# A change to a kernel

A Trainium2 kernel in raw Bass. Each change is traced through the code before it is run; then its result is given, and at the end why.

## The inputs

From the reference program:

~~~python
D_MODEL = 2048
BATCH = 1
SEQ = 256
DEPTH = 2
HEAD_DIM = 128
MIX_WIDTH = 2048
Q_BLOCK = 128
ROPE_THETA = 10000.0
EPS = 1e-6
MASKED = -1e30
FORCED = 1e9
NSA_HEADS = 8
NSA_KV_GROUPS = 2
NSA_CMP_LEN = 32
NSA_CMP_STRIDE = 16
NSA_CMP_HIDDEN = 256
NSA_SEL_LEN = 64
NSA_SEL_TOPN = 16
NSA_WINDOW = 512
DIFF_HEADS = 4
DIFF_QK_DIM = 64
DIFF_V_DIM = 128
DSA_HEADS = 12
DSA_KV_HEADS = 4
IDX_HEADS = 16
IDX_DIM = 64
DSA_TOPK_MAX = 256
MEM_HEADS = 4
MEM_LEN = 256
EVEN_SPLITS = (
    NSA_HEADS * HEAD_DIM,
    6 * NSA_KV_GROUPS * HEAD_DIM,
    NSA_HEADS * 3,
    NSA_HEADS * HEAD_DIM,
    DIFF_HEADS * 2 * DIFF_QK_DIM,
    DIFF_HEADS * 2 * DIFF_QK_DIM,
    DIFF_HEADS * DIFF_V_DIM,
    DIFF_HEADS * DIFF_V_DIM,
    MEM_HEADS * HEAD_DIM,
    MEM_HEADS * HEAD_DIM,
)
EVEN_IN = sum(EVEN_SPLITS)
ODD_IN = sum(ODD_SPLITS)
DEPTH_2 = 1
POOL_WIDTH = 1024
POOL_WINDOWS = (2, 4, 8, 16)
POOL_GROUPS = len(POOL_WINDOWS)
POOL_GROUP = POOL_WIDTH // POOL_GROUPS
def setup_inputs(seed=0):
    out = dict(first_inputs(seed))
    for name, value in second_inputs(seed + 1).items():
        if name != "x":
            out[name + "_2"] = value
    return out
def setup_inputs(seed=0):
    import zlib
    import numpy as np
    out = dict(_drawn_inputs(seed))
    spreads = {}
    factors = {'norm_gain': 3.049,
     'mem_norm_gain': 8.0,
     'mem_qk_gain': 8.0,
     'nsa_qk_gain': 8.0,
     'diff_qk_gain': 5.539,
     'diff_lambda': 7.103,
     'diff_subln_gain': 6.381,
     'dsa_qk_gain': 8.0,
     'g_mix_2': 4.806,
     'g_cross_2': 8.0,
     'g_mem_2': 8.0,
     'g_ffn_2': 64.0,
     'g_final_2': 7.839}
    for name, (base, spread) in spreads.items():
        noise = np.random.default_rng([zlib.crc32(name.encode()), seed]).standard_normal(out[name].shape)
        drawn = base * np.exp(spread * noise) if base else spread * noise
        out[name] = __import__('jax').numpy.asarray(drawn.astype(out[name].dtype))
    for name, factor in factors.items():
        out[name] = (out[name] * factor).astype(out[name].dtype)
    return out
~~~

## The kernel

This version passes the check below. Parts that the changes do not touch are left out, as marked.

~~~python
import math
from contextlib import ExitStack
import concourse.bass as bass
from concourse import mybir
import numpy as np
F32 = mybir.dt.float32
F32R = mybir.dt.float32r
BF16 = mybir.dt.bfloat16
I32 = mybir.dt.int32
U32 = mybir.dt.uint32
ALU = mybir.AluOpType
ACT = mybir.ActivationFunctionType
AX = mybir.AxisListType.X
P = 128
D = 2048
S = 256
NT = S // P
KC = D // P
# ... lines 19 to 22 left out
RAW = 4
COLS = 512
STEP_GZ, STEP_CI = 352, 368
N_CMP, CMP_STRIDE, CMP_LEN, CMP_HID = 15, 16, 32, 256
# ... lines 27 to 75 left out
def build_in(nc, A, out, ctx):
    def sb(name, shape, dt=F32):
        return ctx.enter_context(nc.sbuf_tensor(name, shape, dt))
    def sem(name):
        return ctx.enter_context(nc.semaphore(name))
    ps = ctx.enter_context(nc.psum_tensor("ps", [P, 8, 512], F32))
    sb("to_2048", [P, 480])
    x = sb("x", [P, NT, D])
    hT = sb("hT", [P, KC, 2, S], F32R)
    hT_hi, hT_lo = hT[:, :, 0], hT[:, :, 1]
    raw = sb("raw", [P, RAW, 2048])
    w_hi = sb("w_hi", [P, 2, 2048], F32R)
    w_lo = sb("w_lo", [P, 2, 2048], F32R)
# ... lines 89 to 96 left out
    gains = sb("gains", [P, 7, KC])
    small = sb("small", [P, 256])
    def W(off, *shape):
        n = int(np.prod(shape))
        assert off + n <= WORK, (off, shape)
        v = work[:, off:off + n]
        if len(shape) == 2:
            v = v.rearrange("p (a b) -> p a b", a=shape[0])
        elif len(shape) == 3:
            v = v.rearrange("p (a b c) -> p a b c", a=shape[0], b=shape[1])
        return v
# ... lines 108 to 110 left out
    item_used = sem("item_used")
# ... lines 112 to 137 left out
    o_used = sem("o_used")
    rel_ready = sem("rel_ready")
    relu_done = sem("relu_done")
    rel_used = sem("rel_used")
    const_in = sem("const_in")
    mem_in = sem("mem_in")
    mem_half = sem("mem_half")
    late_in = sem("late_in")
    bank_done = sem("bank_done")
    quarter_sq = sem("quarter_sq")
# ... lines 148 to 153 stand in the diff
    x_in = sem("x_in")
    fin_in = sem("fin_in")
    fin_sum = sem("fin_sum")
    fin_var = sem("fin_var")
    fin_sd = sem("fin_sd")
    dve_out = sem("dve_out")
    mix_hi = sem("mix_hi")
    mix_ready = sem("mix_ready")
    mix_lo = sem("mix_lo")
    gelu_done = sem("gelu_done")
# ... lines 164 to 187 left out
    class Gemm:
        def __init__(self, w, c0, c1, dst, step=COLS, order=(0, 1, 2, 3)):
# ... lines 190 to 195 left out
            for c in range(c0, c1, step):
# ... lines 197 to 199 left out
                for j in order if c == c0 else range(4):
                    at = 4 * KC // 4 * P * c + j * P * 4 * n
                    items.append(Item(w[at:at + P * 4 * n].rearrange("(p x) -> p x", p=P), (4, n)))
    class OutGemm:
        def __init__(self, w, parts, columns):
# ... lines 205 to 208 left out
            for j, c, _, _ in self.steps[0] + self.steps[1]:
                at = 4 * KC // 4 * P * COLS * c + j * P * 4 * COLS
# ... lines 211 to 280 left out
    QTR = 32
    PARTS = E1 // QTR
# ... lines 283 to 287 left out
    u_first = [n_static + QTR * order.index(("U", q)) for q in range(PARTS)]
    v_first = [n_static + QTR * order.index(("V", q)) for q in range(PARTS)]
    HALVED, HLOOPS = PARTS - 2, QTR // RAW // 2
    c_first = [QTR * (q + (q > HALVED)) for q in range(PARTS)]
    turn_counts = [(0, 0)]
    class Turn:
        def __init__(self, blocks, split=False, dve_only=False):
            self.first, self.blocks, self.split = len(turn_counts) - 1, blocks, split
            for b, (_, outs) in enumerate(blocks):
# ... lines 297 to 300 left out
                elif (self.first + b) % 2 == 0 and not dve_only:
# ... lines 302 to 311 left out
    def row_turn(src, gain, quarters=(0, 1, 2, 3), shift=0):
        blocks = []
        for k in [4 * q + e for q in quarters for e in (0, 2)]:
            blocks.append(([src[:, t, (k + i - shift) * P:(k + i - shift + 1) * P] for i in range(2) for t in range(NT)],
                           [(hT_hi[:, k + i], hT_lo[:, k + i], (i * S, (i + 1) * S),
# ... lines 317 to 442 left out
    CTS = [W(QTR * S * q, QTR, S) for q in range(2)]
    E1T = W(19936, S)
    E2T = W(20192, S)
    GT = W(20448, S)
    IOTA = W(20704, P)
    def WB(off, *shape):
        return W(off, int(np.prod(shape)) // 2).bitcast(BF16)
    hot_r = WB(16384, 2, TG, P).rearrange("p (b t r) -> p b t r", b=2, t=TG)
    hot_e = WB(17408, 2, TG, QTR).rearrange("p (b t e) -> p b t e", b=2, t=TG)
    hot_g = WB(17664, 2, 3, TG, QTR).rearrange("p (b n t e) -> p b n t e", b=2, n=3, t=TG)
# ... lines 453 to 458 stand in the diff
    V16 = W(12288, NT, 16, 16)
    I16F = W(12800, NT, 16, 16)
    CAND = W(13312, 8, 256)
    SC16 = W(15360, NT, 8, 16)
    CI16F = W(15616, NT, 8, 16)
    OTHER = 18432
    PICK = W(8192, 8, 256)
    KEYS = W(16128, NT, 3, P)
    SKN = W(16896, 2, P)
    MXK = W(16896, NT, 8)
# ... lines 469 to 484 left out
    def _(sp):
# ... lines 486 to 503 left out
        for n, (what, q) in enumerate(order):
            base, src = n_static + QTR * n, uu if what == "U" else vv
            if (what, q) == ("V", HALVED):
                for k in range(2):
                    with sp.Fori(0, HLOOPS) as i:
                        for s in range(RAW):
                            sp.wait_ge(lo_done, 4 * i + (base + 16 * k + s - RAW + 1))
                            rows = src[bass.ds(8 * i + (q * QTR + 2 * s), 2)][:, :, 1024 * (1 - k):1024 * (2 - k)]
# ... lines 512 to 514 left out
            with sp.Fori(0, QTR // RAW) as i:
                for s in range(RAW):
                    sp.wait_ge(lo_done, 4 * i + (base + s - RAW + 1))
                    sp.dma_start(raw[:, s], src[bass.ds(4 * i + (q * QTR + s), 1)].rearrange("a p c -> p (a c)")
# ... lines 519 to 533 left out
    class Steps:
# ... lines 535 to 546 left out
        def arrive(self):
            self.phase += 1
            self.eng.drain().then_inc(over, 1)
        def wait_all(self):
            self.eng.wait_ge(over, 3 * self.phase)
        def begin(self, g):
            self.slot, self.base = -1, g if isinstance(g, int) else 4 * g.first
# ... lines 554 to 560 left out
        def pair_at(self, slot):
            self.pairs += 1
            self.eng.drain().then_inc(both, 1)
            yield from self.until(slot)
            self.eng.wait_ge(both, 2 * self.pairs)
        def pair(self):
            self.pairs += 1
            self.eng.drain().then_inc(both, 1)
            self.eng.wait_ge(both, 2 * self.pairs)
        def hand(self):
            self.eng.drain().then_inc(handed, 1)
# ... lines 572 to 583 left out
    def _(pe):
# ... lines 585 to 608 left out
        def gemm(g, side=None, turned=None, turning=None):
            n_full = sum(w == g.step for w in g.widths)
            def group(i, q, width, turned=None, turning=None, order=(0, 1, 2, 3)):
                par = (g.first + q) % 2
                for j in range(4):
# ... lines 614 to 617 left out
                    for k in range(4):
                        c = 4 * order[j] + k
                        for t in range(NT):
                            o = ps[:, 2 * par + t, 0:width]
                            hi, lo = hT_hi[:, c, t * P:(t + 1) * P], hT_lo[:, c, t * P:(t + 1) * P]
                            wh = w_hi[:, j % 2, k * width:(k + 1) * width]
                            wl = w_lo[:, j % 2, k * width:(k + 1) * width]
                            pe.matmul(o, hi, wh, start=(j + k == 0), stop=False)
                            pe.matmul(o, hi, wl, start=False, stop=False)
                            mm = pe.matmul(o, lo, wh, start=False, stop=(j == 3 and k == 3))
                    mm.then_inc(item_used, 1)
# ... lines 629 to 634 left out
            def emptied(i):
                if not isinstance(i, int) or g.dve0 + i - 1 > 0:
# ... lines 637 to 640 left out
            if pairs:
# ... lines 642 to 647 left out
                with pe.Fori(first, pairs) as r:
# ... lines 649 to 655 left out
        def out_part(g, p, rows=None, ahead=0, turning=None, side=None):
# ... lines 657 to 660 left out
            for m, (j, c, begins, ends) in enumerate(steps):
# ... lines 662 to 670 left out
                for k in range(4):
                    for t in range(NT):
                        o = ps[:, 2 * ((g.first + n_sum) % 2) + t, :]
                        hi, lo = hT_hi[:, 4 * j + k, t * P:(t + 1) * P], hT_lo[:, 4 * j + k, t * P:(t + 1) * P]
                        wh, wl = w_hi[:, n % 2, k * COLS:(k + 1) * COLS], w_lo[:, n % 2, k * COLS:(k + 1) * COLS]
                        pe.matmul(o, hi, wh, start=begins and k == 0, stop=False)
                        pe.matmul(o, hi, wl, start=False, stop=False)
                        mm = pe.matmul(o, lo, wh, start=False, stop=ends and k == 3)
                mm.then_inc(item_used, 1)
# ... lines 680 to 703 left out
        def scores(n):
# ... lines 705 to 708 left out
            for i in range(2):
                o = ps[:, u["bank"], i * w:(i + 1) * w]
                if u["mask"] is not None:
                    pe.matmul(o, identb[:], u["mask"][:, u["tile"], 0:w], start=(i == 0), stop=False,
                              skip_group_check=True)
                    mm = pe.matmul(o, u["q"][i], u["k"][i][:, 0:w], start=False, stop=True, skip_group_check=True)
                else:
                    mm = pe.matmul(o, u["q"][i], u["k"][i][:, 0:w], start=(i == 0), stop=True,
                                   skip_group_check=True)
# ... lines 718 to 788 left out
        def cmp_gemm(side):
            for j in range(2):
                pe.wait_ge(evac_act, cmp_act0 - 1 + j)
                pe.wait_ge(evac_dve, cmp_dve0 - 1 + j)
                for q in range(4):
# ... lines 794 to 796 left out
                    for l in range(8):
                        o = ps[0:32, 2 * ((cmp_first + j) % 2), 0:CMP_HID]
                        hi, lo = c_hi[:, q % 2, l * 32:l * 32 + 32], c_lo[:, q % 2, l * 32:l * 32 + 32]
                        wh = w_hi[:, n % 2, l * CMP_HID:(l + 1) * CMP_HID]
                        wl = w_lo[:, n % 2, l * CMP_HID:(l + 1) * CMP_HID]
                        first, last = q + l == 0, q == 3 and l == 7
                        pe.matmul(o, hi, wh, start=first, stop=False)
                        pe.matmul(o, hi, wl, start=False, stop=False)
                        mm = pe.matmul(o, lo, wh, start=False, stop=last)
                    mm.then_inc(item_used, 1)
                    st.side(side, n)
        def first_side():
# ... lines 809 to 826 left out
            for j in range(2):
                for g in range(2):
                    for c in range(2):
                        mm = pe.matmul(ps[0:N_CMP, 7, (2 * j + g) * P:(2 * j + g + 1) * P],
                                       CHT[:, j, c, g * 16:g * 16 + N_CMP], W2[:, j, c], start=(c == 0), stop=(c == 1),
                                       skip_group_check=True)
# ... lines 833 to 841 left out
        def compressed(r):
            if r == 0:
                for t in range(NT):
                    for h in range(8):
                        mm = pe.matmul(ps[:, 2, t * P + h * 16:t * P + h * 16 + N_CMP], AQT[:, h, t * P:(t + 1) * P],
                                       KCT[:, h // 4, 0:N_CMP], start=(t + h == 0), stop=True, skip_group_check=True)
# ... lines 848 to 886 left out
        def index_side():
# ... lines 888 to 895 left out
            for v in range(16):
# ... lines 897 to 899 left out
                for i in range(2):
                    mm = pe.matmul(ps[:, 4 + v % 2, i * S:(i + 1) * S], IQT[:, b, t * P:(t + 1) * P], IKZ[:, i],
                                   start=(i == 0), stop=True, skip_group_check=True)
# ... lines 903 to 973 left out
        for j in range(4):
            n = 4 * co_first + j
            pe.wait_ge(lo_done, n + 1)
            for t in range(NT):
# ... lines 978 to 980 left out
                for k in range(4):
                    hi, lo = hT_hi[:, k, t * P:(t + 1) * P], hT_lo[:, k, t * P:(t + 1) * P]
                    wh, wl = w_hi[:, n % 2, k * 512:(k + 1) * 512], w_lo[:, n % 2, k * 512:(k + 1) * 512]
                    pe.matmul(o, hi, wh, start=(k == 0), stop=False)
                    pe.matmul(o, hi, wl, start=False, stop=False)
                    mm = pe.matmul(o, lo, wh, start=False, stop=(k == 3))
            mm.then_inc(item_used, 1)
# ... lines 988 to 1008 left out
        for g in range(4):
# ... lines 1010 to 1012 left out
            for j in range(4):
# ... lines 1014 to 1017 left out
                for k in range(4):
                    for c in range(4):
# ... lines 1020 to 1024 left out
                        pe.matmul(o, w_hi[:, n % 2, a:a + P], hT_hi[:, kc], start=first, stop=False,
                                  skip_group_check=True)
                        pe.matmul(o, w_hi[:, n % 2, a:a + P], hT_lo[:, kc], start=False, stop=False,
                                  skip_group_check=True)
                        mm = pe.matmul(o, w_lo[:, n % 2, a:a + P], hT_hi[:, kc], start=False, stop=last,
                                       skip_group_check=True)
                mm.then_inc(item_used, 1)
                if g == 0 and j < 2:
                    scaled_pair(j + 2)
                if g == 0 and j == 2:
                    turn(plan["sk"])
                if j == 2 and g > 0:
                    key_scores(g - 1)
        key_scores(3)
        st.meet()
        def activations(i, s, q):
# ... lines 1041 to 1063 stand in the diff
            b = s % 2
            pe.wait_ge(rows_ready, 4 * i + n)
            pe.wait_ge(hot_ready, 4 * i + n)
            pe.wait_ge(gate_used, 4 * i + n)
            for k in range(TG):
                o = ps[:, bank + b, k * QTR:(k + 1) * QTR]
                for n in range(3):
                    mm = pe.matmul(o, hot_r[:, b, k], hot_g[:, b, n, k], start=n == 0, stop=n == 2)
            mm.then_inc(gate_ready, 1)
        def outputs(i, s, q, first, last):
# ... lines 1074 to 1076 left out
            for b in range(8):
# ... lines 1078 to 1080 left out
                wh, wl = w_hi[:, s % 2, n * 512:(n + 1) * 512], w_lo[:, s % 2, n * 512:(n + 1) * 512]
                pe.matmul(o, ch, wh, start=first and b in fresh, stop=False, skip_group_check=True)
                pe.matmul(o, ch, wl, start=False, stop=False, skip_group_check=True)
                mm = pe.matmul(o, cl, wh, start=False,
                               stop=last and (q == PARTS - 1 or b < 4), skip_group_check=True)
                if last and b < 7:
                    mm.then_inc(bank_done, 1)
            mm.then_inc(item_used, 1)
        def half_outputs(i, s, k, first=False):
            pe.wait_ge(lo_done, 4 * i + (v_first[HALVED] + 16 * k + s + 1))
            for j in range(2):
# ... lines 1092 to 1096 left out
                for t in (1, 0):
                    if first and k == 1 and j + t == 0:
                        pe.wait_ge(gate_used, STEPS * (PARTS - 1) + 16 + 2)
                    for m in range(2):
# ... lines 1101 to 1103 left out
                        wh, wl = w_hi[:, s % 2, a:a + 512], w_lo[:, s % 2, a:a + 512]
                        pe.matmul(o, ch, wh, start=first and j == 0 and t == 0, stop=False, skip_group_check=True)
                        pe.matmul(o, ch, wl, start=False, stop=False, skip_group_check=True)
                        mm = pe.matmul(o, cl, wh, start=False, stop=False, skip_group_check=True)
                mm.then_inc(item_used if j else c_used, 1)
        LOOPS = QTR // RAW
        with pe.Fori(0, LOOPS) as i:
# ... lines 1111 to 1114 left out
        pe.drain().then_inc(gate_ready, 2)
        with pe.Fori(0, LOOPS) as i:
# ... lines 1117 to 1120 left out
        for q in range(PARTS):
            if q == HALVED:
                for k in range(2):
                    for s in range(RAW):
                        half_outputs(0, s, k, s == 0)
                    with pe.Fori(1, HLOOPS) as i:
# ... lines 1127 to 1131 left out
            with pe.Fori(1, LOOPS - 1) as i:
                for s in range(RAW):
                    outputs(i, s, q, False, False)
            for s in range(RAW):
                outputs(LOOPS - 1, s, q, False, s == RAW - 1)
            if q < HALVED:
                pe.wait_ge(flushed, 4 * q + 2)
                with pe.Fori(0, LOOPS) as i:
# ... lines 1140 to 1169 left out
    def _(act):
# ... lines 1171 to 1179 left out
        def split(q, s, size):
            if not isinstance(q, int) or 4 * q + s >= 2:
                act.wait_ge(item_used, 4 * q + (s - 1))
            act.wait_ge(landed[s], 16 * q + 16)
            act.activation(w_hi[:, s % 2, 0:size], raw[:, s, 0:size], ACT.Copy).then_inc(hi_done, 1)
# ... lines 1185 to 1201 left out
        def gemm(g, side=None, turned=None, turning=None, rows=None):
            def evac(i):
                if g.adds:
                    return
                act.wait_ge(item_used, 4 * (g.first + i) + 4)
                par, w = (g.first + i) % 2, g.widths[i]
                dst = g.dst[1 + i][:, 0, 0:w] if isinstance(g.dst, tuple) else g.dst[:, 0, i * g.step:i * g.step + w]
                act.wait_ge(norm_r, norms[0])
                act.activation(dst, ps[:, 2 * par, 0:w], ACT.Copy, scale=sm(NR)).then_inc(evac_act, 1)
# ... lines 1211 to 1249 left out
        def turn_steps(T):
            for b, (srcs, outs) in enumerate(T.blocks):
                n = T.first + b
                if T.split:
                    act.wait_ge(turn_ready, n + 1)
                    for hi, lo, (c0, c1), gain in outs:
                        act.activation(hi, ps[:, 4 + n % 4, c0:c1], ACT.Copy,
                                       scale=1.0 if gain is None else gain).then_inc(turn_act, 1)
                elif n % 2 == 0:
                    act.wait_ge(turn_ready, n + 1)
                    for dst, (r0, r1), (c0, c1), scale in outs:
# ... lines 1261 to 1263 left out
                        act.activation(dst, src, ACT.Copy, scale=scale or 1.0).then_inc(turn_act, 1)
# ... lines 1265 to 1269 left out
        def attend_steps(T):
            N = len(T.units)
            lag = 2 if T.aside and T.rework else 1
            for r in range(N + lag):
# ... lines 1274 to 1284 left out
                if r >= lag:
# ... lines 1286 to 1292 left out
                    act.activation(PTB[:, n % 2, 0:m], ps[:, pt, 0:m * P].rearrange("p (m q) -> p m q", m=m),
                                   ACT.Copy).then_inc(pt_ready, 1)
# ... lines 1295 to 1372 left out
        def block(m):
            if m >= 2:
                act.wait_ge(item_used, 4 * cmp_first + m - 1)
            act.activation(c_hi[:, m % 2], WINDOWS[:, m // 4, m % 4 * S:(m % 4 + 1) * S], ACT.Copy).then_inc(blk_hi, 1)
# ... lines 1377 to 1469 left out
        def compressed(r):
# ... lines 1471 to 1473 left out
            if r == 6:
                act.wait_ge(comp_mm, 2)
                act.activation(PCT, ps[:, 3, 0:2 * P].rearrange("p (t k) -> p t k", t=NT), ACT.Copy
# ... lines 1477 to 1484 left out
        def pool_side():
# ... lines 1486 to 1493 left out
            for b in range(2):
                act.activation(MIXT[:, 2 * b:2 * b + 2], ps[:, 4 + b, :].rearrange("p (a t) -> p a t", a=2), ACT.Copy)
# ... lines 1496 to 1502 left out
        def index_side():
# ... lines 1504 to 1513 left out
            for v in range(16):
# ... lines 1515 to 1523 left out
                elif v % 2 == 1:
# ... lines 1525 to 1550 left out
        act.activation(sm(144), sm(145), ACT.Copy)
# ... lines 1552 to 1567 left out
        def hidden(j):
            act.wait_ge(item_used, 4 * cmp_first + 4 * j + 4)
# ... lines 1570 to 1615 left out
        for c in range(8):
            act.wait_ge(mix_ready, c // 2 + 1)
            act.activation(hT_hi[:, c], ps[:, 4 + c // 2, (c % 2) * S:(c % 2 + 1) * S], ACT.Copy,
# ... lines 1619 to 1657 left out
        def scale_rows(q):
            act.activation(Y[:, 0, q * 512:(q + 1) * 512], x[:, 0, q * 512:(q + 1) * 512], ACT.Copy, scale=sm(NR)
# ... lines 1660 to 1666 left out
        def pq_evac(g):
            act.wait_ge(item_used, 4 * (pq_first + g) + 4)
            act.activation(PQT[:, 4 * g:4 * g + 2], ps[:, 2 * (g % 2), :].rearrange("p (a t) -> p a t", a=2),
                           ACT.Copy).then_inc(evac_act, 1)
        def take_scores(g):
            act.wait_ge(key_ready, 2 * g + 1)
            act.activation(SC[:, 0, 4 * g:4 * g + 4], ps[:, 4 + 2 * g % 4, :].rearrange("p (a t) -> p a t", a=4),
                           ACT.Copy).then_inc(key_act, 1)
        for g in range(4):
            for j in range(4):
                ahead(4 * (pq_first + g) + j, g == 3 and j == 3)
                if g + j == 0:
                    turn_pair("x4")
                if g == 0 and j == 2:
                    turn(plan["sk"])
                if j == 1 and g > 0:
                    pq_evac(g - 1)
                if j == 2 and g > 0:
                    take_scores(g - 1)
        pq_evac(3)
        take_scores(3)
        act.drain().then_inc(gelu_done, 2)
        st.meet()
        def activate(i, s, q):
            c = CTS[q % 2][:, bass.ds(4 * i + s, 1)].rearrange("p a t -> p (a t)")
            if q > 0:
                act.wait_ge(sums_done, 4 * i + ((q - 1) * QTR + s + 3))
# ... lines 1694 to 1704 stand in the diff
            for s in range(RAW):
                if q == 0 and s == RAW - 2:
                    st.pair()
                    act.activation(SC16, SC16, ACT.Exp)
                if s < RAW - 1 or q == 0:
                    u_split(LOOPS - 1, s, q)
# ... lines 1711 to 1716 stand in the diff
            act.activation(c_hi[:, s % 2], CTS[q % 2][:, bass.ds(4 * i + s, 1)].rearrange("p a t -> p (a t)"),
                           ACT.Copy).then_inc(c_hi_done, 1)
        LOOPS = QTR // RAW
        settle()
        u_part(0)
        turn(plan["keys"])
        st.pair()
        u_part(1)
        st.meet()
        def half_high(i, s, k, j):
            if j == 0:
                act.wait_ge(c_used, 4 * i + (16 * k + s))
            elif not isinstance(i, int) or 16 * k + 4 * i + s > 0:
                act.wait_ge(item_used, 4 * i + (v_first[HALVED] + 16 * k + s))
            act.activation(c_hi[:, j], CTS[HALVED % 2][:, bass.ds(8 * i + (2 * s + j), 1)].rearrange("p a t -> p (a t)"),
                           ACT.Copy).then_inc(c_hi_done, 1)
        def half_step(i, s, k, end=False):
# ... lines 1734 to 1737 left out
            elif k == 0:
                half_high(0, 0, 1, 0)
        for q in range(PARTS):
# ... lines 1741 to 1745 left out
            if q == HALVED:
                half_high(0, 0, 0, 0)
                for k in range(2):
                    with act.Fori(0, HLOOPS - 1) as i:
# ... lines 1750 to 1754 left out
            if q > HALVED:
                act.wait_ge(gate_used, STEPS * PARTS + 2)
                act.wait_ge(c_used, QTR)
# ... lines 1758 to 1761 left out
            if q < HALVED:
                u_split(LOOPS - 1, RAW - 1, q + 1)
            for s in range(RAW):
                v_step(0, s, False)
            with act.Fori(1, LOOPS - 1) as i:
                for s in range(RAW):
                    v_step(i, s, False)
            for s in range(RAW):
                v_step(LOOPS - 1, s, True)
            if q < HALVED:
                split(LOOPS - 1 + v_first[q] // 4 + 1, 1, 2048)
# ... lines 1773 to 1779 left out
                               accum_out=sm(128 + b)).then_inc(fin_sum, 1)
            act.wait_ge(fin_var, t + 1)
            act.activation(sm(138 + t), sm(136 + t), ACT.Sqrt).then_inc(fin_sd, 1)
        for t in range(NT):
            act.wait_ge(fin_r, t + 1)
            act.wait_ge(fin_mul, 2 * t + 2)
            act.activation(x[:, t, 0:1024], XG[:, t], ACT.Copy, scale=sm(136 + t)).then_inc(act_out, 1)
            act.wait_ge(act_out, t + 1)
            act.dma_start(out[0, t * P:(t + 1) * P, 0:1024], x[:, t, 0:1024]).then_inc(out_done, 16)
# ... lines 1789 to 1794 stand in the diff
                pool.wait_ge(fin_add, b + 1)
                piece = slice((b % 4) * 512, (b % 4 + 1) * 512)
                pool.tensor_tensor(XG[:, t, piece], x[:, t, piece], GFIN[:, piece], ALU.mult).then_inc(fin_mul, 1)
    @block.vector
    def _(dve):
        st = Steps(dve, dve_step)
        done = st.done
        sqs = [0]
        reworked = [0]
        norms = [0]
        def split(q, s, size):
            dve.wait_ge(hi_done, 4 * q + (s + 1))
            dve.tensor_tensor(w_lo[:, s % 2, 0:size], raw[:, s, 0:size], w_hi[:, s % 2, 0:size].bitcast(F32),
# ... lines 1808 to 1825 left out
        def gemm(g, side=None, turned=None, turning=None, normed=False):
            def evac(i):
                dve.wait_ge(item_used, 4 * (g.first + i) + 4)
                par, w = (g.first + i) % 2, g.widths[i]
                if g.adds:
                    for t in range(NT):
                        xs = x[:, t, i * g.step:i * g.step + w]
                        e = dve.tensor_tensor(xs, xs, ps[:, 2 * par + t, 0:w], ALU.add)
                else:
                    dst = g.dst[1 + i][:, 1, 0:w] if isinstance(g.dst, tuple) else g.dst[:, 1, i * g.step:i * g.step + w]
# ... lines 1836 to 1851 left out
        def out_part(g, p, rows=None, fore=0, turning=None, side=None):
            first, sum0, steps = g.part(p)
            n_sum = sum0
            def evac(m):
                dve.wait_ge(item_used, first + m + 1)
                for t in range(NT):
                    xs = x[:, t, steps[m][1] * COLS:(steps[m][1] + 1) * COLS]
                    e = dve.tensor_tensor(xs, xs, ps[:, 2 * ((g.first + n_sum) % 2) + t, :], ALU.add)
# ... lines 1860 to 1874 left out
        def norm_part(slot, short):
            if slot == (1 if short else 3):
                norms[0] += 1
                dve.wait_ge(norm_sum, 2 * norms[0])
                dve.tensor_scalar(sm(NSUM, 2), sm(NSUM, 2), 1.0 / D, EPS, ALU.mult, ALU.add).then_inc(norm_var, 1)
# ... lines 1880 to 1886 left out
        def turn_steps(T):
            for b, (srcs, outs) in enumerate(T.blocks):
# ... lines 1889 to 1898 left out
                elif n % 2 == 1:
# ... lines 1900 to 1913 left out
        def attend_steps(T):
            N = len(T.units)
            lag = 2 if T.aside and not T.rework else 3
            for r in range(N + lag):
# ... lines 1918 to 1923 left out
                if 1 <= r <= N:
# ... lines 1925 to 1928 left out
                    if u["kind"] == "dilated":
# ... lines 1930 to 1932 left out
                        dve.tensor_reduce(sm(RSUM + c, 2), pb, AX, ALU.add).then_inc(a_ready, 1)
# ... lines 1934 to 1936 left out
                    if u["kind"] == "diff":
# ... lines 1938 to 1940 left out
                        dve.scalar_tensor_tensor(out=p0, in0=p1, scalar=sm(RINV + c + 1), in1=p0,
                                                 op0=ALU.mult, op1=ALU.add).then_inc(a_ready, 1)
# ... lines 1943 to 1947 left out
                if r >= lag:
# ... lines 1949 to 1954 left out
                    if u["kind"] == "gated" and not u["sets"]:
                        for i in range(2):
                            y = u["dst"][:, i * P:(i + 1) * P]
                            e = dve.scalar_tensor_tensor(out=y, in0=o[:, i], scalar=sm(RINV + c + i), in1=y,
                                                         op0=ALU.mult, op1=ALU.add)
                    elif u["kind"] == "diff":
# ... lines 1961 to 1970 left out
        def rotate_steps(src, dst, n, dh, C, Sn, r=None, rows=P, ta=TA, tb=TB_):
# ... lines 1972 to 1986 left out
            done(dve.tensor_tensor(dst, nc_, nb, ALU.add))
# ... lines 1988 to 1990 left out
        def qk_steps(jobs, mid, rope_table, at=None, off0=0, scratch=(SQ, TA, TB_, TAB)):
# ... lines 1992 to 1994 left out
            for src, n, dh, g, scale, rope, where in jobs:
# ... lines 1996 to 1998 left out
                dve.tensor_reduce(small[0:rows, SS + off:SS + off + n], hv(W(sq, n * dh)[0:rows], n), AX,
                                  ALU.add).then_inc(sq_free, 1)
# ... lines 2001 to 2005 left out
            for (src, n, dh, *_), o in zip(jobs, offs):
                rows = src.shape[0]
                v = small[0:rows, SS + o:SS + o + n]
                dve.tensor_scalar(v, v, 1.0 / dh, EPS, ALU.mult, ALU.add)
# ... lines 2010 to 2081 left out
        def windows(j):
            t4 = WINDOWS[:, j].rearrange("p (l g c) -> p l g c", l=CMP_LEN, g=2)
            src = RAWT[:, 2 * j:2 * j + 2]
            for g in range(2):
                w = src[:, g].rearrange("p (c l) -> p l c", l=CMP_STRIDE)
                for h in range(2):
                    e = dve.tensor_tensor(t4[:, 16 * h:16 * h + 16, g, 0:N_CMP], w[:, :, h:h + N_CMP],
                                          PET[:, j, 16 * h:16 * h + 16].unsqueeze(2).broadcast_to([P, 16, N_CMP]),
                                          ALU.add)
            done(e)
        def lambdas():
            done(dve.tensor_tensor(LAM[:, 0], LAM[:, 0], LAM[:, 1], ALU.mult))
            done(dve.tensor_tensor(LAM[:, 2], LAM[:, 2], LAM[:, 3], ALU.mult))
            dve.tensor_reduce(sm(LAMC + 2), LAM[:, 0], AX, ALU.add)
            dve.tensor_reduce(sm(LAMC + 3), LAM[:, 2], AX, ALU.add)
# ... lines 2097 to 2100 left out
        def first_side():
# ... lines 2102 to 2124 left out
            done(dve.tensor_scalar(sm(LAMC + 4), sm(LAMC + 4), -(0.8 - 0.6 * math.exp(0.0)), None, ALU.add))
# ... lines 2126 to 2176 left out
        def compressed(r):
            if r == 1:
                done(dve.tensor_scalar(VB, VIS, -1.0, -MASKED, ALU.add, ALU.mult))
                dve.wait_ge(comp_mm, 1)
                for t in range(NT):
# ... lines 2182 to 2184 left out
                    done(dve.tensor_tensor(pc, pc, bh8(VB[:, t, 0:N_CMP]), ALU.add))
# ... lines 2186 to 2188 left out
            if r == 3:
                dve.wait_ge(comp_exp, 1)
                for t in range(NT):
                    pc = PC[:, t].rearrange("p (h c) -> p h c", h=8)
                    done(dve.tensor_tensor(pc, pc, VIS[:, t].unsqueeze(1).broadcast_to([P, 8, 16]), ALU.mult))
                    done(dve.tensor_reduce(MX[:, t], pc, AX, ALU.add))
# ... lines 2195 to 2198 left out
            if r in (11, 14):
# ... lines 2200 to 2202 left out
                for h in range(8):
                    y = Y[:, t, h * P:(h + 1) * P]
                    e = dve.scalar_tensor_tensor(out=y, in0=ps[:, 2 + h // 4, (h % 4) * P:(h % 4 + 1) * P],
                                                 scalar=GATE[:, t, 3 * h:3 * h + 1], in1=y, op0=ALU.mult, op1=ALU.add)
# ... lines 2207 to 2215 left out
        def rotate_part(c0):
            for t in range(NT):
# ... lines 2218 to 2227 left out
                done(dve.tensor_tensor(x2, r[2], r[3], ALU.add))
        def pool_side():
# ... lines 2230 to 2237 left out
            done(dve.tensor_scalar(kk, ang, 1.0 / (2 * math.pi), 12582912.0, ALU.mult, ALU.add))
            done(dve.tensor_scalar(kk, kk, -12582912.0, None, ALU.add))
# ... lines 2240 to 2248 left out
            for c in parts:
                done(dve.scalar_tensor_tensor(out=ang, in0=kk, scalar=-c, in1=ang, op0=ALU.mult, op1=ALU.add))
            done(dve.tensor_scalar(ANG_R[:, :, 1], ang, math.pi, -math.pi, ALU.min, ALU.max))
            done(dve.tensor_scalar(tmp2, ang, math.pi / 2, None, ALU.is_gt))
            done(dve.scalar_tensor_tensor(out=ang, in0=tmp2, scalar=-2 * math.pi, in1=ang, op0=ALU.mult, op1=ALU.add))
            done(dve.tensor_scalar(ang, ang, math.pi / 2, None, ALU.add))
# ... lines 2255 to 2268 left out
        def index_side():
# ... lines 2270 to 2292 left out
            for v in range(16):
                t, b = v // 8, v % 8
                dve.wait_ge(relu_done, v + 1)
                for i in range(2):
                    e = dve.scalar_tensor_tensor(
                        out=accs[t], in0=W(SCR + 512 * (v % 2) + S * i, S),
                        scalar=C_PROJ[:, t, 3648 + 2 * b + i:3649 + 2 * b + i],
                        in1=causal[:, t] if b + i == 0 else accs[t], op0=ALU.mult, op1=ALU.add)
# ... lines 2301 to 2307 left out
                elif v % 2 == 1:
# ... lines 2309 to 2384 left out
        for c in range(8):
            dve.wait_ge(mix_hi, c - c % 2 + 2)
            dve.scalar_tensor_tensor(out=hT_lo[:, c], in0=ps[:, 4 + c // 2, (c % 2) * S:(c % 2 + 1) * S],
                                     scalar=sm(176 + c), in1=hT_hi[:, c].bitcast(F32), op0=ALU.mult,
# ... lines 2389 to 2408 left out
        for j in range(4):
            ahead(4 * co_first + j, j == 3)
            dve.wait_ge(item_used, 4 * co_first + j + 1)
            for t in range(NT):
                xs = x[:, t, j * 512:(j + 1) * 512]
                e = dve.tensor_tensor(xs, xs, ps[:, 2 * (j % 2) + t, :], ALU.add)
# ... lines 2415 to 2417 left out
        done(dve.tensor_reduce(sm(NSUM, 2), sm(SQUARES, 8).rearrange("p (t q) -> p t q", t=NT), AX, ALU.add))
        dve.tensor_scalar(sm(NSUM, 2), sm(NSUM, 2), 1.0 / D, EPS, ALU.mult, ALU.add).then_inc(norm_var, 1)
# ... lines 2420 to 2431 left out
        def pq_evac(g):
            dve.wait_ge(item_used, 4 * (pq_first + g) + 4)
# ... lines 2434 to 2452 left out
        def choose():
# ... lines 2454 to 2461 left out
            for t in range(NT):
                vv = V16[:, t].rearrange("p (h j) k -> p h j k", j=2)
                done(dve.tensor_tensor(CAND.rearrange("p h (a b) -> p h a b", a=16),
                                       vv[:, :, 0].unsqueeze(3).broadcast_to([P, 8, 16, 16]),
                                       vv[:, :, 1].unsqueeze(2).broadcast_to([P, 8, 16, 16]), ALU.add))
# ... lines 2467 to 2472 left out
            for j in range(2):
                done(dve.tensor_copy(CI16F.rearrange("p t h k -> p (t h) k"), CI16U[:, 1 + j]))
                for t in range(NT):
# ... lines 2476 to 2483 left out
                    done(dve.tensor_reduce(hv(KEYS[:, t, j], 8), pk, AX, ALU.add))
# ... lines 2485 to 2495 left out
        for g in range(4):
            for j in range(4):
# ... lines 2498 to 2506 left out
                elif g > 1 or j > 2 and g > 0:
# ... lines 2508 to 2512 left out
        LOOPS = QTR // RAW
        def u_split(i, s, q):
            split(i + (u_first[q] // 4 + (s + 2) // 4), (s + 2) % 4, 2048)
        settle()
        spent = 0.0
        for n in range(QTR - 2):
            u_split(n // 4, n % 4, 0)
# ... lines 2520 to 2524 left out
        u_split(LOOPS - 1, RAW - 2, 0)
        st.pair()
        for t in range(NT):
            done(dve.tensor_reduce(MXK[:, t], SC16[:, t], AX, ALU.add))
# ... lines 2529 to 2532 left out
        dve.drain().then_inc(sums_done, 1)
        turn(plan["keys"])
        dve.drain().then_inc(gate_used, 2)
        u_split(LOOPS - 1, RAW - 1, 0)
        st.pair()
        def hots(i, s, g):
            dve.wait_ge(gate_ready, 4 * i + (g * STEPS + s + 1))
            tokens = bass.ds(4 * TG * i + TG * s, TG)
            dve.tensor_tensor(hot_e[:, s % 2], IOTA_B[:, g * QTR:(g + 1) * QTR].unsqueeze(1).broadcast_to([P, TG, QTR]),
                              E2B[:, tokens].unsqueeze(2).broadcast_to([P, TG, QTR]), ALU.is_equal
# ... lines 2543 to 2547 left out
            dve.tensor_tensor(hot_g[:, s % 2], hot_e[:, s % 2].unsqueeze(1).broadcast_to([P, 3, TG, QTR]),
                              GATES[:, :, tokens].unsqueeze(3).broadcast_to([P, 3, TG, QTR]), ALU.mult
                              ).then_inc(hot_ready, 1)
        def weigh(i, s, g, bank=2):
            dve.wait_ge(gate_ready, 4 * i + (g * STEPS + s + 3))
            c = CTS[g % 2][:, :, bass.ds(4 * TG * i + TG * s, TG)]
            dve.tensor_tensor(c, c, ps[:, bank + s % 2, 0:TG * QTR].rearrange("p (t e) -> p e t", t=TG), ALU.mult
                              ).then_inc(gate_used, 1)
        def add_halves(i, s, q):
            dve.wait_ge(item_used, 4 * i + (u_first[q] + s + 1))
            dve.tensor_reduce(CTS[q % 2][:, bass.ds(4 * i + s, 1)].rearrange("p a t -> p (a t)"),
                              ps[:, s % 2, :].rearrange("p (n t) -> p t n", n=2), AX, ALU.add).then_inc(sums_done, 1)
        def weave(q, g):
            def step(i, s, last=False):
                more = not (last and s == RAW - 1)
                if more:
                    hots(i + (s + 1) // RAW, (s + 1) % RAW, g)
                    u_split(i, s, q)
                elif g == HALVED:
# ... lines 2567 to 2570 left out
            with dve.Fori(0, LOOPS - 1) as i:
                for s in range(RAW):
                    step(i, s)
            for s in range(RAW):
                step(LOOPS - 1, s, True)
        dve.drain().then_inc(sums_done, 1)
# ... lines 2577 to 2586 left out
        def half_low(i, s, k, j):
            dve.wait_ge(c_hi_done, 8 * i + (c_first[HALVED] + 32 * k + 2 * s + j + 1))
            dve.tensor_tensor(c_lo[:, j], CTS[HALVED % 2][:, bass.ds(8 * i + (2 * s + j), 1)].rearrange("p a t -> p (a t)"),
                              c_hi[:, j].bitcast(F32), ALU.subtract).then_inc(c_lo_done, 1)
        def half_step(i, s, k, end=False):
# ... lines 2592 to 2594 left out
            if k == 1 and isinstance(i, int) and i + s == 0:
                for b in (2, 3):
                    xs = x[:, 0, b * 512:(b + 1) * 512]
                    dve.wait_ge(item_used, v_first[HALVED] + 16)
                    dve.tensor_tensor(xs, xs, ps[:, b, :], ALU.add).then_inc(flushed, 1)
# ... lines 2600 to 2606 left out
            elif k == 0:
# ... lines 2608 to 2610 left out
        for q in range(PARTS):
            def low_c(i, s):
                dve.wait_ge(c_hi_done, 4 * i + (c_first[q] + s + 1))
                dve.tensor_tensor(c_lo[:, s % 2], CTS[q % 2][:, bass.ds(4 * i + s, 1)].rearrange("p a t -> p (a t)"),
# ... lines 2615 to 2620 left out
            if q == HALVED:
                half_low(0, 0, 0, 0)
                for k in range(2):
# ... lines 2624 to 2626 left out
                    with dve.Fori(k, HLOOPS - 1) as i:
# ... lines 2628 to 2633 left out
            if q < HALVED:
                u_split(LOOPS - 1, RAW - 1, q + 1)
# ... lines 2636 to 2639 left out
            with dve.Fori(1, LOOPS - 1) as i:
                for s in range(RAW):
                    v_step(i, s, False)
            for s in range(RAW):
                v_step(LOOPS - 1, s, True)
            def bank_ends(b):
                if b < 7:
                    dve.wait_ge(bank_done, 7 * (q - (q > HALVED)) + b + 1)
                else:
                    dve.wait_ge(item_used, v_first[q] + QTR)
# ... lines 2650 to 2657 left out
        def variance(t):
            dve.wait_ge(fin_sum, 4 * t + 4)
            done(dve.tensor_reduce(sm(136 + t), sm(128 + 4 * t, 4), AX, ALU.add))
            dve.tensor_scalar(sm(136 + t), sm(136 + t), 1.0 / D, EPS, ALU.mult, ALU.add).then_inc(fin_var, 1)
# ... lines 2662 to 2695 left out
    def cut(w, step=COLS):
# ... lines 2697 to 2729 left out
~~~

## The check

Each version is built for the chip and then run in the instruction-level simulator with its race detector on. The run must end, and the outputs must be finite and agree with the reference within bounds. A version can fail by a data race, a semaphore race, a deadlock, NaN or inf, wrong values, a read of memory that it has not written, or a refusal by the build. The simulator fills memory that was never written with NaN and refuses most reads of bytes that still belong to an earlier tile.

## Change 1, to the kernel above

~~~diff
--- before.py
+++ after.py
@@ -148,6 +148,8 @@
     rows_act = sem("rows_act")
     rows_dve = sem("rows_dve")
     c_used = sem("c_used")
+    pool_sums = sem("pool_sums")
+    halves = sem("halves")
     fin_add = sem("fin_add")
     fin_mul = sem("fin_mul")
     fin_r = sem("fin_r")
@@ -453,6 +455,7 @@
     GATES = WB(18432, 3, S).rearrange("p (n t) -> p n t", n=3)
     E1B, E2B, IOTA_B = WB(18816, S), WB(18944, S), WB(19072, P)
     REST = W(19136, 2, S)
+    HALVES = W(20832, 2, 2 * S)
     PQT = W(0, KC, S)
     SKT = W(4096, 2, P)
     SC = W(8192, NT, 16, P)
@@ -1041,23 +1044,16 @@
             pe.wait_ge(lo_done, 4 * i + (u_first[q] + s + 1))
             if q > 0:
                 pe.wait_ge(sums_done, 4 * i + ((q - 1) * QTR + s + 1))
-                for k0 in range(0, KC, 2):
-                    for k in (k0, k0 + 1):
-                        pe.matmul(ps[:, s % 2, :], w_hi[:, s % 2, k * P:(k + 1) * P],
-                                  hT[:, k].rearrange("p n t -> p (n t)"), start=(k == 0), stop=False,
-                                  skip_group_check=True)
-                    for k in (k0, k0 + 1):
-                        mm = pe.matmul(ps[:, s % 2, 0:S], w_lo[:, s % 2, k * P:(k + 1) * P], hT_hi[:, k], start=False,
-                                       stop=(k == KC - 1), skip_group_check=True)
-                mm.then_inc(item_used, 1)
-                return
-            pe.wait_ge(gelu_done, 4 * i + (s + 1))
-            o = ps[:, s % 2, 0:S]
-            for k in range(KC):
-                wh, wl = w_hi[:, s % 2, k * P:(k + 1) * P], w_lo[:, s % 2, k * P:(k + 1) * P]
-                pe.matmul(o, wh, hT_hi[:, k], start=(k == 0), stop=False)
-                pe.matmul(o, wh, hT_lo[:, k], start=False, stop=False)
-                mm = pe.matmul(o, wl, hT_hi[:, k], start=False, stop=(k == KC - 1))
+            else:
+                pe.wait_ge(halves, 4 * i + (s + 1))
+            for k0 in range(0, KC, 2):
+                for k in (k0, k0 + 1):
+                    pe.matmul(ps[:, s % 2, :], w_hi[:, s % 2, k * P:(k + 1) * P],
+                              hT[:, k].rearrange("p n t -> p (n t)"), start=(k == 0), stop=False,
+                              skip_group_check=True)
+                for k in (k0, k0 + 1):
+                    mm = pe.matmul(ps[:, s % 2, 0:S], w_lo[:, s % 2, k * P:(k + 1) * P], hT_hi[:, k], start=False,
+                                   stop=(k == KC - 1), skip_group_check=True)
             mm.then_inc(item_used, 1)
         def dense(i, s, g, bank=2):
             n = g * STEPS + s + 1
@@ -1694,11 +1690,23 @@
                 act.activation(c, c, ACT.Gelu_apprx_tanh).then_inc(gelu_done, 1)
                 return
             act.wait_ge(item_used, 4 * i + (u_first[q] + s + 1))
-            act.activation(c, ps[:, s % 2, 0:S], ACT.Gelu_apprx_tanh).then_inc(gelu_done, 1)
+            act.wait_ge(pool_sums, 4 * i + (s + 1))
+            act.activation(HALVES[:, s % 2], ps[:, s % 2, :], ACT.Copy).then_inc(halves, 1)
+            if s > 0:
+                gelu(i, s - 1)
+            elif not isinstance(i, int) or i > 0:
+                gelu(i - 1, RAW - 1)
+        def gelu(i, s):
+            act.wait_ge(pool_sums, 4 * i + (s + 3))
+            c = CTS[0][:, bass.ds(4 * i + s, 1)].rearrange("p a t -> p (a t)")
+            act.activation(c, c, ACT.Gelu_apprx_tanh).then_inc(gelu_done, 1)
         def u_split(i, s, q):
             split(i + (u_first[q] // 4 + (s + 2) // 4), (s + 2) % 4, 2048)
         def u_part(q):
-            with act.Fori(0, LOOPS - 1) as i:
+            for s in range(RAW):
+                u_split(0, s, q)
+                activate(0, s, q)
+            with act.Fori(1, LOOPS - 1) as i:
                 for s in range(RAW):
                     u_split(i, s, q)
                     activate(i, s, q)
@@ -1711,6 +1719,8 @@
                 activate(LOOPS - 1, s, q)
                 if q == 0 and s == RAW - 2:
                     st.pair()
+            if q == 0:
+                gelu(LOOPS - 1, RAW - 1)
         def high(i, s, q):
             if not isinstance(i, int) or 4 * i + s >= 2 or q > HALVED and s == 1:
                 act.wait_ge(item_used, 4 * i + (v_first[q] + s - 1))
@@ -1789,6 +1799,12 @@
         act.wait_ge(out_done, 64)
     @block.gpsimd
     def _(pool):
+        pool.drain().then_inc(pool_sums, 2)
+        with pool.Fori(0, QTR // RAW) as i:
+            for s in range(RAW):
+                pool.wait_ge(halves, 4 * i + (s + 3))
+                c = CTS[0][:, bass.ds(4 * i + s, 1)].rearrange("p a t -> p (a t)")
+                pool.tensor_tensor(c, HALVES[:, s % 2, 0:S], HALVES[:, s % 2, S:2 * S], ALU.add).then_inc(pool_sums, 1)
         pool.wait_ge(fin_in, 16)
         for t in range(NT):
             for b in range(4 * t, 4 * t + 2):
~~~

### Trace

1. The hunks, in order.
 - Semaphores `pool_sums` and `halves` are created.
 - `HALVES = W(20832, 2, 2 * S)` takes 1024 fp32 words of `work`, two slots of 512.
 - PE `activations`: the q = 0 branch loses `pe.wait_ge(gelu_done, 4 * i + (s + 1))` and gains `pe.wait_ge(halves, 4 * i + (s + 1))`. Its three-matmul form is replaced by the 512-wide form into bank `s % 2`.
 - ACT `activate`, q = 0: it waits on `item_used` and `pool_sums`, copies the bank to `HALVES[:, s % 2]`, increments `halves`, then calls `gelu` for the previous step.
 - `gelu` is new: it waits on `pool_sums`, works in place on `CTS[0]` and increments `gelu_done`.
 - `u_part` peels trip 0, and a last `gelu(LOOPS - 1, RAW - 1)` is added.
 - GpSimd: `pool.drain().then_inc(pool_sums, 2)`, then 32 adds from `HALVES` to `CTS[0]`, each behind a wait on `halves`.

2. Space and overlap of `HALVES`. `GT = W(20448, S)` ends at 20704 and `IOTA = W(20704, P)` ends at 20832, so `HALVES` starts exactly where the last printed region ends and runs to 21856. `W` asserts `off + n <= WORK`. The value of `WORK` is in left-out lines, so neither the assert nor overlap with unprinted regions can be settled. Nothing printed overlaps.

3. Matmul shape. `hT` is `[P, KC, 2, S]`, so `hT[:, k].rearrange("p n t -> p (n t)")` is 512 columns, one 2 KiB bank in fp32. The Trainium skill's PSUM page allows one matmul up to 512 output columns. For k = 0 `start` is set on a write covering the full bank; for k = 1 it is clear, so it adds. The `w_lo` matmuls write columns 0 to 255 with `start=False` and add to the same group. Columns 0 to 255 then hold hi·hi + lo·hi, and columns 256 to 511 hold hi·lo. Their sum is the three-term product of the removed code, so the values are right.

4. New operands on ACT and GpSimd. `act.activation(HALVES[:, s % 2], ps[:, s % 2, :], ACT.Copy)` reads PSUM and writes SBUF, which ScalarE may do. `pool.tensor_tensor(c, HALVES..., HALVES..., ALU.add)` has only SBUF operands, so the rule that GpSimd cannot touch PSUM is respected.

5. Who writes what before its first read? ACT writes `HALVES` slot n % 2 at step n, GpSimd reads it after its wait on `halves`, and `gelu` reads `CTS[0]` after `pool_sums >= 4 * i + (s + 3)`. With GpSimd's initial 2, step 0 needs 3, meaning one add done. Step 31 needs 34 = 2 + 32, which is reachable if all 32 adds run. For slot reuse, ACT step n waits for `pool_sums >= n + 1`. At n = 2 that is 3, add 0 finished, so slot 0 is free. At n = 0 and 1 the credit of 2 covers the waits 1 and 2. This semaphore counts correctly, provided that GpSimd gets through its own waits.

6. The same count for `halves`. PE at step n = 4i + s waits for `halves >= n + 1`. The protocol it replaces waited for `gelu_done >= n + 1`, and there ACT gave a credit before the loop: `act.drain().then_inc(gelu_done, 2)`. With it, steps 0 and 1 passed at 1 and 2, and step 2 needed 3, meaning the gelu of step 0 had emptied bank 0. Does `halves` receive a like credit?

7. Increments of `halves`. The name is introduced by this diff, so lines outside the diff cannot refer to it. Inside the diff the only increment is `act.activation(HALVES[:, s % 2], ps[:, s % 2, :], ACT.Copy).then_inc(halves, 1)`. The credit line still names `gelu_done`, and the new drain on GpSimd names `pool_sums`. No line gives `halves` its 2.

8. First trip by hand, i = 0, s = 0, q = 0.
 - `halves` is 0. PE passes `lo_done`, then stops at `halves >= 1`.
 - ACT reaches `act.wait_ge(item_used, u_first[0] + 1)`. That value comes from `mm.then_inc(item_used, 1)` at the end of PE's step 0, which has not been issued. The increment of `halves` stands behind this wait on the same queue.
 - GpSimd waits for `halves >= 3`.
 - PE waits for ACT's copy and ACT waits for PE's matmuls: a cycle with no outside increment.

9. Could the wait be met by an earlier `item_used` count? `u_first[0]` is `n_static` plus an offset by position, and `split` and the final reads use the same numbering: `v_first[q] + QTR` is awaited for the end of a quarter. The value `u_first[q] + s + 1` is therefore the count after that very item, as in the passing code, where ACT reads the bank behind the identical wait. No earlier item supplies it.

10. The last trip confirms the missing 2. ACT increments `halves` 32 times in all. PE's largest wait at n = 31 is 32, and GpSimd's largest is 28 + 3 + 3 = 34. GpSimd could never meet 34 even if PE were released, so its loop end is unreachable on any schedule.

11. Remaining places. `gelu` is defined after `activate` but before `u_part(0)` runs, so the name resolves. `gelu(i - 1, RAW - 1)` is reached inside the `Fori` because `isinstance(i, int)` is false there, and the peeled trip with i = 0 skips it at s = 0. The final `gelu(LOOPS - 1, RAW - 1)` brings the `gelu_done` total to 2 + 32 from this phase, as before. PE lines 1111 to 1114, which call `activations`, are left out, but the wait sits inside the function, ahead of any matmul.

12. Weighing. The matmul regrouping, the `pool_sums` counting and the operand rules hold. The unseen `WORK` bound is only a possibility. The uncredited `halves` semaphore is certain: PE's first up-projection step waits for 1 while the sole producer waits for that step. The forecast is a hang at the start of this phase, before any later value or race can matter.

Verdict before the run: it deadlocks (chance of passing: 3 in 100).

### Result

The version deadlocked.

~~~text
DeadlockException: Deadlock detected!
simulate(): machine quiescent with 51 timeline(s) still parked — deadlock:
  core 0 I-14423: parked on SemWait { wait: SyncWait { sync_type: semaphore, id: 106, ant_name: Some("item_used"), wait_mode: sem_ge_imm, wait_value: Some(245), wait_reg: None }, receive_overhead_ns: 4 }
  core 0 I-18410: parked on SemWait { wait: SyncWait { sync_type: semaphore, id: 104, ant_name: Some("hi_done"), wait_mode: sem_ge_imm, wait_value: Some(247), wait_reg: None }, receive_overhead_ns: 7 }
  core 0 I-20749: parked on SemWait { wait: SyncWait { sync_type: semaphore, id: 105, ant_name: Some("lo_done"), wait_mode: sem_ge_reg, wait_value: None, wait_reg: Some("SP_tmp_569") }, receive_overhead_ns: 0 }
  core 0 I-20899: parked on SemWait { wait: SyncWait { sync_type: semaphore, id: 147, ant_name: Some("halves"), wait_mode: sem_ge_reg, wait_value: None, wait_reg: Some("Pool_tmp_15808") }, receive_overhead_ns: 8 }
[cut]
~~~

## Trying a fix

Steps 7 and 8 found it: `halves` has no starting credit. The `item_used` wait for 245 is `u_first[0] + 1` with `u_first[0]` at 244. Since `hi_done` 247 is also missing, ACT stands in `u_split(0, 0, 0)`, ahead of `activate`, whose wait has the same value. PE's line is cut.

~~~diff
--- before.py
+++ after.py
@@ -1683,4 +1683,5 @@
         take_scores(3)
         act.drain().then_inc(gelu_done, 2)
+        act.drain().then_inc(halves, 2)
         st.meet()
         def activate(i, s, q):
~~~

With 2 credited, PE step n waits for n + 1, so copy n - 2 has emptied its bank, and GpSimd's wait for n + 3 means copy n has landed; the largest, 34, equals 2 + 32. The credit stands before `st.meet()`. The `gelu_done` total is unchanged for any left-out reader. The first fault may have hidden an overlap of `HALVES` with a left-out region, or an ordering fault in unseen lines; these are smaller risks. Chance of passing: 82 in 100.

The patched version passed the check.

The run confirms that the credit on `halves` ends the deadlock, and no second fault showed; the patched version was not run on a chip. The patch cures the fault and gives up no part of the change. It credits the two banks that are free at the start, so it adds no more order than needed. No printed line waits on `gelu_done` any longer; whether its old credit still serves left-out lines is open.

## Why change 1 failed

A wait for at least a count can be met only by increments that do not themselves depend on it, so a two-bank handshake must account for its two free banks: credit them before the first step, or leave out or lower the waits by the same count. The rule comes from the code's semaphore arithmetic. Before the change, `act.drain().then_inc(gelu_done, 2)` gave PE that credit. A chip would hang as well (not run): the Trainium skill's page on hangs names unsatisfiable semaphore waits as a usual cause.

The trace in hindsight. The forecast was right, by the real cause; step 7 decided it. Step 8 is false in one place: "ACT reaches `act.wait_ge(item_used, u_first[0] + 1)`" in `activate`. `u_split(0, 0, 0)` comes first and its `split` waits for the same value. The cycle is unchanged.

Step 10 recounts correctly: 32 increments against 34, which the patched version meets with 2 + 32.

Step 2 left `WORK` open and step 11 relied on left-out PE calls. The failing version ran in the simulator, so the assert in `W` held. The patched version keeps `HALVES` and passed, so the check found no harmful overlap.

To carry over. When a change moves a two-slot handshake to a new semaphore, list every increment of that name and check that every wait on it allows for the same initial credit and that this credit moved too or the waits were lowered by it, by computing the first and last wait against the total.
